# A change to a kernel

A Trainium2 kernel in raw Bass. Each change is traced through the code before it is run; then its result is given, and at the end why.

## The inputs

From the reference program:

~~~python
D_MODEL = 1024
BATCH = 1
SEQ = 512
DEPTH = 2
DEC_BATCH = 8
DEC_SEQ = 1
PAST_LEN = 256
PAGE_SIZE = 128
HEAD_DIM = 64
A_WIDTH = D_MODEL // 2
A_HEADS = A_WIDTH // HEAD_DIM
A_KV_HEADS = A_HEADS // 4
KV_WIDTH = A_KV_HEADS * HEAD_DIM
CMP_BLOCK = 32
CMP_STRIDE = CMP_BLOCK // 2
SEL_BLOCK = 64
SEL_TOP = 16
WINDOW = 512
FORCE_SCORE = 1.0e4
ROT_DIM = HEAD_DIM // 4
ROPE_THETA = 500000.0
B_WIDTH = D_MODEL // 4
CONV_W = 31
C_WIDTH = D_MODEL // 4
C_HEADS = C_WIDTH // HEAD_DIM
LORA_W = 32
LORA_A = 32
LORA_G = 64
RW_SPLITS = (C_WIDTH, C_WIDTH, C_WIDTH, LORA_W, LORA_A, LORA_G)
RW_COLS = sum(RW_SPLITS)
IN_SPLITS = (A_WIDTH,) + (KV_WIDTH,) * 6 + (3 * A_HEADS, B_WIDTH, B_WIDTH, RW_COLS)
IN_COLS = sum(IN_SPLITS)
D_FF = 11 * D_MODEL // 4
RMS_EPS = 1e-6
LN_EPS = 1e-5
GN_EPS = 64e-5
kernel_name = 'nsa_conv_rwkv7_hybrid_step'
~~~

The reference program's inputs, by name, type and shape:

~~~text
x_prompt: float32 [1, 512, 1024]
x_sample: float32 [8, 1, 1024]
cache_cmp_k: float32 [2, 20, 128, 2, 64]
cache_cmp_v: float32 [2, 20, 128, 2, 64]
cache_sel_k: float32 [2, 20, 128, 2, 64]
cache_sel_v: float32 [2, 20, 128, 2, 64]
cache_win_k: float32 [2, 8, 256, 2, 64]
cache_win_v: float32 [2, 8, 256, 2, 64]
state_conv: float32 [2, 8, 30, 256]
state_shift: float32 [2, 8, 896]
state_wkv: float32 [2, 8, 4, 64, 64]
page_table: int32 [8, 2]
w_in: float32 [2, 1024, 2712]
w_out: float32 [2, 1024, 1024]
norms: float32 [2, 6, 1024]
grp_norm: float32 [2, 1024]
ffn_gate: float32 [2, 2, 1024, 2816]
ffn_up: float32 [2, 2, 1024, 2816]
ffn_down: float32 [2, 2, 2816, 1024]
cmp_pe: float32 [2, 2, 32, 64]
cmp_w: float32 [2, 2, 2048, 64]
conv_w: float32 [2, 31, 256]
conv_b: float32 [2, 256]
conv_ln_g: float32 [2, 256]
conv_ln_b: float32 [2, 256]
conv_pw: float32 [2, 256, 256]
conv_pw_b: float32 [2, 256]
rw_mu: float32 [2, 896]
rw_w0: float32 [2, 256]
rw_w2: float32 [2, 32, 256]
rw_a0: float32 [2, 256]
rw_a2: float32 [2, 32, 256]
rw_g2: float32 [2, 64, 256]
rw_kk: float32 [2, 256]
rw_ka: float32 [2, 256]
rw_rk: float32 [2, 4, 64]
rw_ln_w: float32 [2, 256]
rw_ln_b: float32 [2, 256]
~~~

## The kernel

This version passes the check below. Parts that the changes do not touch are left out, as marked.

~~~python
# ... lines 1 to 6 stand in the diff
I32 = mybir.dt.int32
ALU = mybir.AluOpType
ACT = mybir.ActivationFunctionType
X = mybir.AxisListType.X
P = 128
DEPTH, D, SEQ, DEC = 2, 1024, 512, 8
TOK = SEQ + DEC
HALF = TOK // 2
KC = D // P
DFF = 2816
FC = DFF // P
HD = 64
NQ, NKV = 8, 2
QT = SEQ // P
PAST, PAGE = 256, 128
NPAGE = PAST // PAGE
CTX = PAST + 1
CB, CS = 32, 16
NCMP = (SEQ - CB) // CS + 1
NCMP_D = (CTX - CB) // CS + 1
XCOLS = SEQ + DEC * PAST
NWIN = (XCOLS + CB - CB) // CS + 1
CW = 31
CH = 64
NCH = SEQ // CH
RWC = 896
COL_ROWS = 512
N_ROWS = 6 * P + 3 * NQ
# ... lines 35 to 38 left out
C_ID, C_ONES, C_BONES, C_ROT, C_CAUS, C_CMPM, C_DMASK, C_LVL, C_LT1, C_STR, C_INC, C_I2, C_COS, C_SIN, C_EPS, C_END = (
    int(v) for v in np.cumsum([0, 128, 128, 128, 128, 128, QT * NCMP, DEC, 6 * HD, HD, HD, HD, HD, 40, 40, 8]))
def constants():
# ... lines 42 to 55 left out
    for t in range(QT):
# ... lines 57 to 85 left out
V_CW = 40
UK = 8
U_UP = (0, 100)
U_DN = (44, 144)
U_IN, U_OUT, U_END = 68, 90, 168
KE = 6
DN_K = ((0, 8), (8, 8), (16, 6))
MILESTONES = {
    "dve_stage": ("conv_ready", "c_centered", "c_scaled", "ob_ready", "lora_in", "conv_done", "kk_raw",
                  "vc_ready", "oacc_ready", "on_ready", "sd_new", "oD_ready", "attn_done",
                  "bonus_in", "g_centered", "oc_ready", "merged_ready"),
    "act_stage": ("c_act", "state_rows", "lora_act", "gates_ready", "w_ready", "oroot"),
    "pool_stage": ("wc_zero", "qz_ready"),
}
SIGNALS = (
    "act_stage act_step ah_ready akv_mm akv_out bonus_in bonus_mm bonus_used cg_sig cmean cmp_out const_in "
    "conv_in conv_state_out conv_state_t croot csq cvar de_ready decayed dm_ready do_ready dp_ready dpt_out "
    "dpt_ready ds_ready dve_stage dve_step dx_mm f_half f_out fa_out fb_mm fb_out fn_ready fq_ready froot fs_done "
    "gD_in gm_ready gmean gr_ready groot gsq gu_used gvar h_ready hh_out hi_ready hq_ready hroot hs_used kd_out "
    "kd_t kkroot kksq kkss kpage_in lo_ready lora_in lora_mm lora_out lora_w_in mat_mm mats_ready mh_ready "
    "ml_ready nat_full0 nat_full1 nat_full2 nat_full3 nm_ready norms_in o_mm o_out o_used odroot om_ready "
    "osq_ready oss_ready ot_ready p_exp p_used page_in pe_in pool_stage pool_step pt_a pt_d pt_ready pv_ready "
    "pw_in pw_ready qr_ready r_ready r_used recip rest_in rope_in rot_ready rot_used rows_st rw_in s_ready sd_in "
    "sg_ready skpage_in sq_added st_mm st_ready stack_out stack_t state_st state_t svpage_in swk_ready swk_t tap "
    "trans_mm u_ready unit_done ur_ready vc_t vec_in vec_t vn_ready vn_t vpage_in wc_in win_ready wkv_st wu_mm "
# ... lines 111 to 133 stand in the diff
    def up(self, name, k=1):
        self.n[name] = self.n.get(name, 0) + k
        return self.n[name]
    def at(self, name):
        return self.n.get(name, 0)
def trunk(nc, a, o):
    es = ExitStack()
    with es:
        def sb(name, shape, dt=F32):
            return es.enter_context(nc.sbuf_tensor(name, shape, dt))
        sems = {name: es.enter_context(nc.semaphore(name)) for name in SIGNALS}
        def S(name):
            return sems[name]
        reached = {}
        lay = [0]
        def at(name, n):
            return n + PER[name] * lay[0]
        def stage(name):
            group = next(g for g, names in MILESTONES.items() if name in names)
            return S(group), MILESTONES[group].index(name) + 1 + lay[0] * len(MILESTONES[group])
        def reach(name):
            sem, n = stage(name)
            group = next(g for g, names in MILESTONES.items() if name in names)
            n -= lay[0] * len(MILESTONES[group])
            assert reached.get(group, 0) == n - 1, f"{name} is out of order"
# ... lines 159 to 161 left out
        ps = es.enter_context(nc.psum_tensor("ps", [P, 8, 512], F32))
# ... lines 163 to 200 left out
        rows = fT[:, 0:5 * N_ROWS].rearrange("p (i n) -> p i n", n=N_ROWS)
# ... lines 202 to 247 left out
        def pe_out_end(pe, e, units):
            for h in range(2):
                for i, (u, m, k0, nk) in enumerate(units):
                    if h == 0:
                        pe.wait_ge(S("lo_ready"), count(u + 1, None))
                    for k in range(nk):
                        ins = pe_products(pe, u, k, 2 * (m % 2), h, actH, actL, k0 + k, False, i == 1 and k == nk - 1)
                    if h:
                        ins.then_inc(S("unit_done"), 1)
# ... lines 257 to 276 left out
        def pe_entry(pe, e, u0):
            for h in range(2):
                for k in range(KC):
                    pe.wait_ge(S("xl_ready"), 16 * e + 8 * h + k + 1)
                    for i in range(2 + h):
# ... lines 282 to 284 left out
                        if h and k == KC - 1:
                            ins.then_inc(S("unit_done"), 1)
# ... lines 287 to 295 left out
        def act_out_half(act, e, h):
# ... lines 297 to 305 left out
            else:
                act.wait_ge(S("unit_done"), U_END * ((e - 1) // 3) + U_DN[(e % 3) == 0] + 24)
# ... lines 308 to 399 left out
        def sp_slot(sp, u, j=None):
            if u + U_END * lay[0] >= 4 or j is not None:
                sp.wait_ge(S("unit_done"), count(u - 3, j))
                if j is not None:
                    sp.sem_inc(fence, 1)
        def sp_unit(sp, u, src, nk=UK, j=None):
            sp_slot(sp, u, j)
            sp.dma_start(nat[:, slot(u), 0:nk, :], src.rearrange("a (k p) n -> p (a k) n", p=P))\
# ... lines 408 to 413 left out
        def act_unit(act, u, nk=UK, j=None):
            act.wait_ge(S(f"nat_full{slot(u)}"), landed(u, j))
            act.activation(wH[:, slot(u), 0:nk, :], nat[:, slot(u), 0:nk, :], ACT.Copy).then_inc(S("hi_ready"), 1)
        def dve_unit(dve, u, nk=UK, j=None):
            dve.wait_ge(S("hi_ready"), count(u + 1, j))
            dve.tensor_tensor(wL[:, slot(u), 0:nk, :], nat[:, slot(u), 0:nk, :], wH[:, slot(u), 0:nk, :].bitcast(F32),
                              ALU.subtract).then_inc(S("lo_ready"), 1)
        def pe_unit(pe, u, bank, xh, xl, k0=0, nk=UK, first=True, last=True, j=None, wait_x=None):
            pe.wait_ge(S("lo_ready"), count(u + 1, j))
            for k in range(nk):
# ... lines 424 to 430 left out
                for h in range(2):
                    ins = pe.matmul(ps[:, bank + h, 0:HALF], wL[:, slot(u), k, :], x[:, half(h)], start=False,
                                    stop=last and k == nk - 1)
            ins.then_inc(S("unit_done"), 1)
        def dn_units(f):
            return [(U_DN[f] + 3 * m + n, m, k0, nk) for m in range(KC) for n, (k0, nk) in enumerate(DN_K)]
# ... lines 437 to 443 left out
        def sp_ffn(sp, l, f):
# ... lines 445 to 456 left out
            for u, m, k0, nk in dn_units(f):
                sp_unit(sp, u, a["ffn_down"][L, f, k0 * P:(k0 + nk) * P, m * P:(m + 1) * P], nk)
# ... lines 459 to 482 left out
        def dve_ffn(dve, f):
            def chunk(c, j=None):
                dve.wait_ge(S("unit_done"), count(U_UP[f] + 2 * c + 1, j))
# ... lines 486 to 490 left out
                dve.wait_ge(S("unit_done"), count(U_UP[f] + 2 * c + 2, j))
# ... lines 492 to 505 left out
        def pe_down(pe, e, f):
            pe.wait_ge(S("gu_used"), chunks(f, FC - 1, None))
            for u, m, k0, nk in dn_units(f)[:-2]:
                if m == 0 and k0 + nk == FC:
# ... lines 510 to 515 left out
                pe_unit(pe, u, 2 * (m % 2), actH, actL, k0, nk, k0 == 0, k0 + nk == FC)
            pe_out_end(pe, e, dn_units(f)[-2:])
        def dve_out(dve, e, f, link=None):
# ... lines 519 to 533 left out
        def act_out(act, e, f):
            units = [u for u, *_ in dn_units(f)]
            for m in range(KC):
# ... lines 537 to 541 left out
                act.wait_ge(S("unit_done"), count(u + 1, None))
# ... lines 543 to 547 left out
        xin = big[:, 0:QT * D].rearrange("p (i n) -> p i n", n=D)
        xin_d = big[0:DEC, QT * D:(QT + 1) * D]
# ... lines 550 to 729 left out
        def pe_turn(pe, first, last):
            for n in range(first, last):
                b = 4 + 2 * n if n < 2 else 2 * (n % 2)
                if n == 0:
                    pe.wait_ge(S("p_used"), at("p_used", 10))
                    pe.wait_ge(S("conv_state_out"), at("conv_state_out", 1))
                if n == 2:
                    pe.wait_ge(S("p_used"), at("p_used", NPROJ))
                if n >= 4:
                    pe.wait_ge(S("rot_used"), at("rot_used", n - 1))
                mm_tokens(pe, b, cst[:, C_ROT:C_ROT + P], proj[:, ROT_TILES[n], :], True, True)\
                    .then_inc(S("rot_ready"), 1)
        def pe_rows(pe, first, last):
            for i in range(first, last):
                m = P if i < QT else DEC
                b = 4 + 2 * (i % 2)
                if i == 0:
                    pe.wait_ge(S("p_used"), at("p_used", T_VW + 1))
                    pe.wait_ge(S("qr_ready"), at("qr_ready", 2))
                    pe.wait_ge(S("croot"), at("croot", 1))
                if i >= 2:
                    pe.wait_ge(S("r_used"), at("r_used", 2 * (i - 1)))
# ... lines 752 to 754 left out
                pe.transpose(ps[0:m, b + 1, 256:256 + 3 * NQ], proj[0:3 * NQ, T_GT, i * P:i * P + m],
                             ident[0:3 * NQ, 0:3 * NQ]).then_inc(S("r_ready"), 1)
        ROT_TILES = (T_KS, T_KW, T_Q, T_Q + 1, T_Q + 2, T_Q + 3)
        def act_project(act, T, link):
            for c in range(2, NPROJ):
                if c + 2 < NPROJ:
                    act_unit(act, U_IN + c + 2)
                if c == 3:
                    act.wait_ge(S("p_used"), at("p_used", 4))
                    act.activation(sg[:, :, :], proj[:, T_CG:T_CG + 2, :], ACT.Sigmoid).then_inc(S("cg_sig"), 1)
# ... lines 765 to 770 left out
            act_rows(act, 2, QT + 1)
        def dve_project_unit(dve, c):
            if 4 <= c + 2 < NPROJ:
                dve_unit(dve, U_IN + c + 2)
            dve.wait_ge(S("unit_done"), count(U_IN + c + 1, None))
            dve.tensor_tensor(halves(proj[:, c, :]), pair(2 * c if c < 4 else 2 * (c % 2)), halves(rstd[:, :]), ALU.mult)\
                .then_inc(S("p_used"), 1)
# ... lines 778 to 793 left out
        def act_rows(act, first, last):
            for i in range(first, last):
                m = P if i < QT else DEC
                b = 4 + 2 * (i % 2)
                act.wait_ge(S("r_ready"), at("r_ready", i + 1))
                act.activation(rows[0:m, i, 0:512], ps[0:m, b, :], ACT.Copy).then_inc(S("r_used"), 1)
                act.activation(rows[0:m, i, 512:N_ROWS], ps[0:m, b + 1, 0:N_ROWS - 512], ACT.Copy)\
                    .then_inc(S("r_used"), 1)
        def dve_rope(dve, T, link, first, last):
            for n in range(first, last):
                t = ROT_TILES[n]
                if n == 0:
                    dve.wait_ge(S("rope_in"), at("rope_in", 16))
                if n == 2:
                    dve.wait_ge(S("unit_done"), at("unit_done", U_IN + NPROJ))
                b = 4 + 2 * n if n < 2 else 2 * (n % 2)
                dst = proj[:, t, :] if n < 2 else qrT[:, n - 2, :]
                dve.wait_ge(S("rot_ready"), at("rot_ready", n + 1))
                dve.wait_ge(S("x_cos"), at("x_cos", n + 1))
                dve.tensor_tensor(halves(dst), pair(b), halves(rope[:, 1, :]), ALU.mult)\
                    .then_inc(S("rot_used"), 1)
                dve.wait_ge(S("rot_used"), at("rot_used", n + 1))
                dve.tensor_tensor(dst, dst, rtq[:, n % 2, :], ALU.add).then_inc(S("qr_ready"), 1)
            dve.wait_ge(S("qr_ready"), at("qr_ready", last))
        def pool_rope(pool, T, link):
            pool.wait_ge(S("rope_in"), at("rope_in", 16))
            pool.wait_ge(S("p_used"), at("p_used", 14))
            for n, t in enumerate(ROT_TILES):
                if n >= 2:
                    pool.wait_ge(S("qr_ready"), at("qr_ready", n - 1))
                pool.tensor_tensor(rtq[:, n % 2, :], proj[:, t, :], rope[:, 0, :], ALU.mult).then_inc(S("x_cos"), 1)
        def sp_rows_out(sp, T, l):
            L = slice(l, l + 1)
            names = ("cmp_k", "cmp_v", "sel_k", "sel_v", "win_k", "win_v")
            sp.wait_ge(S("r_used"), at("r_used", 2 * (QT + 1)))
            for n, name in enumerate(names):
                sp.dma_start(o[f"p_{name}"][L].rearrange("a b (i p) g d -> p (a b i) (g d)", p=P),
                             rows[:, 0:QT, n * P:(n + 1) * P]).then_inc(S("rows_st"), 16)
                if n < 4:
                    dst = o[f"s_{name}"][L].rearrange("a b t g d -> (a b t) (g d)")
                else:
                    dst = o[f"s_{name}"][L, :, PAST - 1].rearrange("a b g d -> (a b) (g d)")
                    src = a[f"cache_{name}"][L, :, 1:PAST].rearrange("a b t g d -> (a b) (t g d)")
                    sp.dma_start(o[f"s_{name}"][L, :, 0:PAST - 1].rearrange("a b t g d -> (a b) (t g d)"), src)\
                        .then_inc(S("rows_st"), 16)
                sp.dma_start(dst, rows[0:DEC, QT, n * P:(n + 1) * P]).then_inc(S("rows_st"), 16)
        def dve_conv_in(dve, T, link):
            dve.wait_ge(S("conv_state_t"), at("conv_state_t", 1))
            dve.tensor_copy(uD[:, :, :, 0:CW - 1].rearrange("p t b j -> p (t b) j"),
                            ps[:, 4, 0:480].rearrange("p (x j) -> p x j", j=CW - 1)).then_inc(S("conv_state_out"), 1)
            link(dve.memset(uP[:, :, 0:CW - 1], 0.0))
            dve.wait_ge(S("cg_sig"), at("cg_sig", 1))
            link(dve.tensor_tensor(uP[:, :, CW - 1:CW - 1 + SEQ], proj[:, T_CV:T_CV + 2, 0:SEQ], sg[:, :, 0:SEQ], ALU.mult))
            dve.tensor_tensor(uD[:, :, :, CW - 1], proj[:, T_CV:T_CV + 2, SEQ:TOK], sg[:, :, SEQ:TOK], ALU.mult)\
                .then_inc(S("u_ready"), 1)
            dve.wait_ge(S("u_ready"), at("u_ready", 1))
            dve.wait_ge(S("conv_state_out"), at("conv_state_out", 1))
        def dve_conv_taps(dve, T, first, last):
            for n in range(first, last):
# ... lines 853 to 855 left out
                if j == 0:
                    dve.tensor_scalar(cT[:, t, 0:SEQ], x, w, vec[:, V_CB + t:V_CB + t + 1], ALU.mult, ALU.add)\
                        .then_inc(S("tap"), 1)
                else:
                    dve.wait_ge(S("tap"), at("tap", n - 1))
                    dve.scalar_tensor_tensor(out=cT[:, t, 0:SEQ], in0=x, scalar=w, in1=cT[:, t, 0:SEQ],
                                             op0=ALU.mult, op1=ALU.add).then_inc(S("tap"), 1)
        def dve_conv_end(dve, T, link):
            dve.wait_ge(S("tap"), at("tap", 2 * CW))
# ... lines 865 to 872 left out
        def pe_conv_state(pe, T):
            pe.wait_ge(S("u_ready"), at("u_ready", 1))
            pe.wait_ge(*stage("ob_ready"))
            pe.wait_ge(S("rot_used"), at("rot_used", 6))
# ... lines 877 to 882 left out
            pe.wait_ge(S("pe_in"), at("pe_in", 64))
            for v in range(2):
                pe.transpose(ps[:, 0, 384 + v * CB:384 + (v + 1) * CB], peN[:, v, :], ident[0:CB, 0:CB])
            pe.wait_ge(S("rw_in"), at("rw_in", 16))
# ... lines 887 to 889 left out
            ins.then_inc(S("state_t"), 1)
        def act_conv_state(act, T, link):
            act.wait_ge(S("state_t"), at("state_t", 1))
# ... lines 893 to 899 left out
        def sp_state_out(sp, T, l):
            L = slice(l, l + 1)
            sp.wait_ge(*stage("state_rows"))
            for dst, src in ((o["p_conv"][L].rearrange("a b j n -> (a b j) n"), cout[0:CW - 1, 0:256]),
# ... lines 904 to 908 left out
                sp.dma_start(dst, src).then_inc(S("state_st"), 16)
        def dve_conv_centre(dve, T, link):
            dve.wait_ge(S("cmean"), at("cmean", 1))
# ... lines 912 to 916 left out
        def dve_conv_scale(dve, T, link):
            dve.wait_ge(S("croot"), at("croot", 1))
# ... lines 919 to 924 left out
        def dve_conv_bias(dve, T, link):
            dve.wait_ge(S("pw_ready"), at("pw_ready", 1))
# ... lines 927 to 931 left out
        def dve_conv_merge(dve, T, link):
            dve.wait_ge(S("croot"), at("croot", 2))
# ... lines 934 to 940 left out
        def act_conv_square(act, T, link):
            act.wait_ge(*stage("c_centered"))
            link(act.activation(sg[:, :, :], cT[:, :, :], ACT.Square))
            act.sem_inc(S("csq"), 1)
        def act_conv_root(act, T):
            act.wait_ge(S("cvar"), at("cvar", 1))
            act.activation(halves(cr[:, :]), pair(4), ACT.Sqrt, scale=1 / 256,
                           bias=cst[:, C_EPS + 1:C_EPS + 2]).then_inc(S("croot"), 1)
# ... lines 949 to 954 left out
        def act_conv_sum(act, T, link):
            act.wait_ge(*stage("ob_ready"))
            link(act.activation(sg[:, :, :], cT[:, :, :], ACT.Square))
            act.sem_inc(S("csq"), 1)
            act.wait_ge(S("cvar"), at("cvar", 2))
            act.activation(halves(cr[:, :]), pair(2), ACT.Sqrt, scale=1 / 256,
                           bias=cst[:, C_EPS:C_EPS + 1]).then_inc(S("croot"), 1)
        def pe_conv_mean(pe, T):
            pe.wait_ge(*stage("conv_ready"))
            pe.wait_ge(S("rot_used"), at("rot_used", 1))
            for t in range(2):
                ins = mm_tokens(pe, 4, ones, cT[:, t, :], t == 0, t == 1)
            ins.then_inc(S("cmean"), 1)
        def pe_conv_var(pe, T):
            pe.wait_ge(S("csq"), at("csq", 1))
            for t in range(2):
                ins = mm_tokens(pe, 4, ones, sg[:, t, :], t == 0, t == 1)
            ins.then_inc(S("cvar"), 1)
        def pe_conv_pw(pe, T):
            pe.wait_ge(S("pw_in"), at("pw_in", 16))
            pe.wait_ge(*stage("c_act"))
            pe.wait_ge(S("r_used"), at("r_used", 2 * (QT + 1)))
# ... lines 977 to 979 left out
            ins.then_inc(S("pw_ready"), 1)
        def pe_conv_sum(pe, T):
            pe.wait_ge(S("csq"), at("csq", 2))
            for t in range(2):
                ins = mm_tokens(pe, 2, ones, sg[:, t, :], t == 0, t == 1)
            ins.then_inc(S("cvar"), 1)
        NB = (XCOLS + CB) // CS
        xc = wks[:, 0:XCOLS + CB].rearrange("p (s n) -> p s n", n=NB)
        PT = wks[:, 2592:4640].rearrange("p (s g n) -> p s g n", s=2, g=2)
        kcmp = wks[:, 4640:4640 + NWIN]
        vcmp = wks[:, 4804:4804 + NWIN]
        vcr = wks[:, 0:P]
# ... lines 992 to 995 left out
        oacc = big[:, 0:QT * 512].rearrange("p (i n) -> p i n", n=512)
# ... lines 997 to 1026 left out
        def sp_compress_w(sp, T, l, v):
            if v == 0:
                sp.wait_ge(*stage("wc_zero"))
            else:
                sp.wait_ge(S("win_ready"), at("win_ready", 1))
            for g in range(2):
                sp.dma_start(wc[g * HD:(g + 1) * HD, :, g * HD:(g + 1) * HD], a["cmp_w"][slice(l, l + 1), v]
                             .rearrange("a (j d) e -> d (a j) e", d=HD)).then_inc(S("wc_in"), 16)
        def pool_compress_zero(pool, T, link):
            pool.wait_ge(S("unit_done"), at("unit_done", U_IN))
# ... lines 1037 to 1040 left out
        def pool_compress(pool, T, link):
            pool.wait_ge(S("unit_done"), at("unit_done", U_IN + NPROJ))
            for v in range(2):
                if v:
                    pool.wait_ge(S("win_ready"), at("win_ready", v))
                pool.tensor_copy(xc[:, :, 0:SEQ // CS], by_phase(proj[:, T_KC + v, 0:SEQ])).then_inc(S("xc_p"), 1)
                if v == 0:
                    pool.wait_ge(*stage("state_rows"))
                pool.tensor_copy(xc[:, :, XCOLS // CS:NB], by_phase(peT[:, v, :])).then_inc(S("xc_p"), 1)
        XB = (0, 1, 6, 7)
        def pe_compress_t(pe, T, v):
            if v == 0:
                pe.wait_ge(S("kpage_in"), at("kpage_in", DEC * NPAGE * 16))
                pe.wait_ge(*stage("state_rows"))
            else:
                pe.wait_ge(S("vpage_in"), at("vpage_in", DEC * NPAGE * 16))
                pe.wait_ge(S("xc_a"), at("xc_a", 1))
                pe.wait_ge(S("xc_d"), at("xc_d", 1))
            for x in range(DEC * NPAGE):
                ins = pe.transpose(ps[:, XB[x // 4], x % 4 * P:(x % 4 + 1) * P], (page_k, page_v)[v][:, x, :], ident)
            ins.then_inc(S("xc_t"), 1)
        def pe_compress(pe, T, v):
            pe.wait_ge(S("wc_in"), at("wc_in", 32 * (v + 1)))
            pe.wait_ge(*stage("ob_ready"))
            pe.wait_ge(S("xc_p"), at("xc_p", 2 * (v + 1)))
            pe.wait_ge(S("xc_a"), at("xc_a", v + 1))
            pe.wait_ge(S("xc_d"), at("xc_d", v + 1))
# ... lines 1068 to 1070 left out
            ins.then_inc(S("win_ready"), 1)
        def act_compress(act, T, link, v):
            act.wait_ge(S("xc_t"), at("xc_t", v + 1))
            if v:
                act.wait_ge(S("win_ready"), at("win_ready", v))
            for x in range(2):
                ins = act.activation(xc[:, :, 32 * (x + 1):32 * (x + 2)], by_phase(ps[:, x, :]), ACT.Copy)
            ins.then_inc(S("xc_a"), 1)
        def dve_compress_in(dve, T, v):
            dve.wait_ge(S("xc_t"), at("xc_t", v + 1))
            if v:
                dve.wait_ge(S("win_ready"), at("win_ready", v))
            for x in range(2):
                ins = dve.tensor_copy(xc[:, :, 32 * (x + 3):32 * (x + 4)], by_phase(ps[:, 6 + x, :]))
            ins.then_inc(S("xc_d"), 1)
        def dve_compress(dve, T, link, v):
            dve.wait_ge(S("win_ready"), at("win_ready", v + 1))
            link(dve.tensor_copy(cbias[:, v:v + 1], ps[:, 4 + v, NWIN - 1:NWIN]))
            link(dve.tensor_scalar((kcmp, vcmp)[v], ps[:, 4 + v, 0:NWIN], cbias[:, v:v + 1], None, ALU.add))
            dve.sem_inc(S("cmp_out"), 1)
        VB = (4, 5, 0)
        def pe_cmp_rows(pe, T):
            pe.wait_ge(S("cmp_out"), at("cmp_out", 2))
# ... lines 1094 to 1098 left out
            ins.then_inc(S("vc_t"), 1)
        def dve_cmp_rows(dve, T, link):
            dve.wait_ge(S("vc_t"), at("vc_t", 1))
            dve.tensor_copy(vcr[0:NCMP, :], ps[0:NCMP, VB[0], 0:P])
# ... lines 1103 to 1107 left out
        def act_gates(act, T, link):
            act.wait_ge(S("r_used"), at("r_used", 2 * (QT + 1)))
            act.activation(gates[:, 0:QT, :], rows[:, 0:QT, 768:792], ACT.Sigmoid)
            link(act.activation(gates[0:DEC, QT, :], rows[0:DEC, QT, 768:792], ACT.Sigmoid))
            act.sem_inc(reach("gates_ready"), 1)
        CMPB = 0
        def keys_of(i, br):
            return (NCMP, 1, NCMP) if br == CMPB else ((i + 1) * P, i + 1, P)
        def width_of(i, br):
            return P if br == CMPB else (128, 256, 512, 512)[i]
        UNITS = [(i, br, t) for i in range(QT) for br in range(3) for t in range(0, 4, 512 // width_of(i, br))]
        DONE = [max(n for n, v in enumerate(UNITS) if v[:2] == (k // 3, k % 3)) + 1 for k in range(3 * QT)]
        def heads_of(u):
            i, br, t0 = UNITS[u]
            w = width_of(i, br)
            return [(t0 + x, g, x * w) for x in range(512 // w) for g in range(2)]
        def pe_scores(pe, u):
            i, br, _ = UNITS[u]
            nk = keys_of(i, br)[0]
            q, k = (qT, kcmp) if br == CMPB else (qrT, kT[br - 1])
            if u >= 2:
                pe.wait_ge(S("p_exp"), at("p_exp", u - 1))
            if u == 1:
                pe.wait_ge(S("kkroot"), at("kkroot", 2))
            for t, g, c in heads_of(u):
                h = slice(g * HD, (g + 1) * HD)
                ins = pe.matmul(ps[:, 2 * (u % 2) + g, c:c + nk], q[h, t, i * P:(i + 1) * P], k[h, 0:nk],
                                start=True, stop=True)
            ins.then_inc(S("s_ready"), 1)
        def pe_prompt(pe, T):
            pe.wait_ge(*stage("vc_ready"))
            pe.wait_ge(S("qr_ready"), at("qr_ready", 6))
            pe_scores(pe, 0)
            pe_scores(pe, 1)
            for u, (i, br, t0) in enumerate(UNITS):
                nk, nt, kk = keys_of(i, br)
                pe.wait_ge(S("p_exp"), at("p_exp", u + 1))
                if u:
                    pe.wait_ge(S("pt_a"), at("pt_a", u))
                    pe.wait_ge(S("pt_d"), at("pt_d", u))
                for t, g, c in heads_of(u):
                    for n in range(nt):
                        ins = pe.transpose(ps[0:kk, 4 + g, c + n * P:c + (n + 1) * P],
                                           prob[:, u % 2, g, c + n * P:c + n * P + kk], ident)
# ... lines 1152 to 1170 stand in the diff
            act.wait_ge(S("nm_ready"), at("nm_ready", u + 1))
            if u >= 2:
                act.wait_ge(S("pt_ready"), at("pt_ready", u - 1))
            for t, g, c in heads_of(u):
                off = (i * 3 + br) * 8 + 2 * t + g
                n = 8 * (u % 2) + (g * 512 + c) // width_of(i, br)
                ins = act.activation(prob[:, u % 2, g, c:c + nk], ps[:, 2 * (u % 2) + g, c:c + nk], ACT.Exp,
                                     scale=SCALE, bias=negm[:, n:n + 1], accum_out=ssum[:, off:off + 1])
            ins.then_inc(S("p_exp"), 1)
        def turned(v, u):
            i, br, _ = UNITS[u]
            return v.rearrange("p (x w) -> p x w", w=width_of(i, br))[:, :, 0:keys_of(i, br)[1] * P]
        def act_prompt(act, T, link):
            act_exps(act, 0)
            for u, (i, br, _) in enumerate(UNITS):
                kk = keys_of(i, br)[2]
                if u + 1 < len(UNITS):
                    act_exps(act, u + 1)
                act.wait_ge(S("pt_ready"), at("pt_ready", u + 1))
                if u >= 2:
                    act.wait_ge(S("pv_ready"), at("pv_ready", u - 1))
                act.activation(turned(PT[0:kk, u % 2, 0, :], u), turned(ps[0:kk, 4, :], u), ACT.Copy)\
                    .then_inc(S("pt_a"), 1)
        def act_prompt_root(act, T, link):
            act.wait_ge(*stage("oacc_ready"))
            for i in range(QT):
# ... lines 1197 to 1200 left out
        def dve_softmax(dve, T, link, u):
            i, br, _ = UNITS[u]
            nk = keys_of(i, br)[0]
            w = width_of(i, br)
            b, m0 = 2 * (u % 2), 8 * (u % 2)
            dve.wait_ge(S("s_ready"), at("s_ready", u + 1))
            scores = ps[:, b:b + 2, :].rearrange("p b (x w) -> p (b x) w", w=w)
            nh = 1024 // w
            if br == CMPB:
                s, m = scores[:, :, 0:nk], cst[:, C_CMPM + i * NCMP:C_CMPM + (i + 1) * NCMP]
            else:
                s, m = scores[:, :, i * P:nk], cst[:, C_CAUS:C_CAUS + P]
            link(dve.tensor_tensor(s, s, m.unsqueeze(1).broadcast_to((P, nh, m.shape[1])), ALU.add))
            link(dve.tensor_reduce(mx[:, m0:m0 + nh], scores[:, :, 0:nk], X, ALU.max))
            dve.tensor_scalar(negm[:, m0:m0 + nh], mx[:, m0:m0 + nh], 0.1 * NEG, -SCALE, ALU.max, ALU.mult)\
                .then_inc(S("nm_ready"), 1)
        def dve_combine(dve, T, link, k):
            i, br = k // 3, k % 3
            dve.wait_ge(S("pv_ready"), at("pv_ready", DONE[k]))
            link(dve.tensor_scalar(coef, ssum[:, k * 8:k * 8 + 8], 1e-30, None, ALU.max))
            link(dve.reciprocal(coef, coef))
            c2 = coef.rearrange("p (t g) -> p t g", g=2)
            link(dve.tensor_tensor(c2, c2, gates[:, i, :].rearrange("p (g t r) -> p t g r", g=2, r=3)[:, :, :, br],
                                   ALU.mult))
            f = coef.unsqueeze(2).broadcast_to((P, NQ, HD))
            src = ps[:, 6 + k % 2, :].rearrange("p (h d) -> p h d", d=HD)
            dst = oacc[:, i, :] if br == 0 else otmp
            dve.tensor_tensor(dst.rearrange("p (h d) -> p h d", d=HD), src, f, ALU.mult).then_inc(S("o_used"), 1)
            dve.wait_ge(S("o_used"), at("o_used", k + 1))
            if br:
                link(dve.tensor_tensor(oacc[:, i, :], oacc[:, i, :], otmp, ALU.add))
        def dve_prompt(dve, T, link):
            dve_softmax(dve, T, link, 0)
            for u, (i, br, _) in enumerate(UNITS):
                kk = keys_of(i, br)[2]
                if u + 1 < len(UNITS):
                    dve_softmax(dve, T, link, u + 1)
                dve.wait_ge(S("pt_ready"), at("pt_ready", u + 1))
# ... lines 1239 to 1249 stand in the diff
            link(dve.reciprocal(osq, osq))
            for i in range(QT):
                link(dve.tensor_scalar(oacc[:, i, :], oacc[:, i, :], osq[:, i:i + 1], None, ALU.mult))
            dve.sem_inc(reach("on_ready"), 1)
            for t in range(4):
                dve.wait_ge(S("ot_ready"), at("ot_ready", t + 1))
                dve.tensor_scalar(merged[:, t, 0:SEQ], ps[:, t, :], vec[:, V_GRP + t:V_GRP + t + 1], None, ALU.mult)\
                    .then_inc(S("om_ready"), 1)
            dve.wait_ge(S("om_ready"), at("om_ready", 4))
        def pe_prompt_out(pe, T):
            pe.wait_ge(*stage("on_ready"))
            for t in range(4):
                for i in range(QT):
                    heads = oacc[:, i, t * P:(t + 1) * P]
                    ins = pe.transpose(ps[:, t, i * P:(i + 1) * P], heads, ident)
                ins.then_inc(S("ot_ready"), 1)
        def pool_qz(pool, T, link):
            pool.wait_ge(S("win_ready"), at("win_ready", 2))
            pool.wait_ge(S("qr_ready"), at("qr_ready", 6))
            link(pool.memset(wks[:, 1152:2176], 0.0))
            for n, q in enumerate((qT, qrT)):
                for g in range(2):
                    h = slice(g * HD, (g + 1) * HD)
                    dst = wks[h, 1152 + 512 * n:1152 + 512 * n + 576].rearrange("p (b x) -> p b x", x=72)
                    link(pool.tensor_copy(dst[:, :, 4 * g:4 * g + 4], q[h, :, SEQ:TOK].rearrange("p t b -> p b t")))
            pool.sem_inc(reach("qz_ready"), 1)
        def sp_decode_in(sp, T, l):
            def window(kind, dst):
                for n in range(2):
                    sp.dma_start(dst[:, 8 * n:8 * n + 8], a[f"cache_win_{kind}"][slice(l, l + 1), 4 * n:4 * n + 4]
                                 .rearrange("a b (n t) g d -> t (a b n) (g d)", t=P)).then_inc(S("wwin_in"), 16)
            sp.wait_ge(S("xc_t"), at("xc_t", 2))
            sp_pages(sp, l, ("sel_k",), (kpage,), "skpage_in")
            sp.wait_ge(*stage("gates_ready"))
            sp.dma_start(gD, gates[0:DEC, QT, :]).then_inc(S("gD_in"), 16)
            sp.wait_ge(S("pt_ready"), at("pt_ready", len(UNITS)))
            sp.wait_ge(*stage("qz_ready"))
            for m in range(2):
                sp.dma_start(sd[:, m * DEC:(m + 1) * DEC, :],
                             a["state_wkv"][slice(l, l + 1), :, 2 * m:2 * m + 2]
                             .rearrange("a b q v k -> (q v) (a b) k")).then_inc(S("sd_in"), 16)
            sp_pages(sp, l, ("sel_v",), (vdn,), "svpage_in")
            sp.wait_ge(S("pv_ready"), at("pv_ready", len(UNITS)))
            window("k", wkd)
            window("v", wvd)
        def pe_decode(pe, T):
            pe.wait_ge(*stage("qz_ready"))
            for br in range(3):
                n = br - 1
                if br == 1:
                    pe_prompt_out(pe, T)
                    pe.wait_ge(S("om_ready"), at("om_ready", 4))
                if br:
                    if br == 1:
                        pe.wait_ge(S("skpage_in"), at("skpage_in", DEC * NPAGE * 16))
                    else:
                        pe.wait_ge(S("wwin_in"), at("wwin_in", 64))
                    for x in range(4):
                        if x >= 2 or br == 2:
                            pe.wait_ge(S("kd_out"), at("kd_out", 4 * n + x - 1))
                        for y in range(4):
                            ins = pe.transpose(ps[:, x % 2, y * P:(y + 1) * P], (kpage, wkd)[n][:, 4 * x + y, :], ident)
                        ins.then_inc(S("kd_t"), 1)
                    pe.wait_ge(S("kd_out"), at("kd_out", 4 * (n + 1)))
# ... lines 1314 to 1324 left out
                ins.then_inc(S("ds_ready"), 1)
                pe_rw_decode(pe, T, 2 * br)
                pe.wait_ge(S("dp_ready"), at("dp_ready", br + 1))
# ... lines 1328 to 1333 left out
                ins.then_inc(S("dpt_ready"), 1)
                if br < 2:
                    pe_rw_decode(pe, T, 2 * br + 1)
                pe.wait_ge(S("dpt_out"), at("dpt_out", br + 1))
                if br == 1:
                    pe.wait_ge(S("svpage_in"), at("svpage_in", DEC * NPAGE * 16))
# ... lines 1340 to 1345 left out
                if br:
                    off = 384 if br == 1 else 640
                    ins = pe.matmul(ps[:, 7, 0:64], rows[0:DEC, QT, off:off + P], dPT[0:DEC, 2, :],
                                    start=False, stop=br == 2, skip_group_check=True)
                ins.then_inc(S("do_ready"), 1)
            pe.wait_ge(S("osq_ready"), at("osq_ready", 1))
            for t in range(4):
                ins = pe.matmul(ps[:, 6, 0:DEC], ones, oD2[:, t, :], start=t == 0, stop=t == 3)
            ins.then_inc(S("oss_ready"), 1)
        def act_decode(act, T, link):
            for br in range(3):
                if br == 1:
                    act_prompt_root(act, T, link)
                if br:
                    for x in range(4):
                        act.wait_ge(S("kd_t"), at("kd_t", 4 * (br - 1) + x + 1))
                        if x == 0 and br == 2:
                            act.wait_ge(S("ds_ready"), at("ds_ready", 2))
                        act.activation(kdT[:, x * 512:(x + 1) * 512], ps[:, x % 2, :], ACT.Copy)\
                            .then_inc(S("kd_out"), 1)
                act.wait_ge(S("dm_ready"), at("dm_ready", br + 1))
                nk = PAST + DEC if br else NCMP_D
                link(act.activation(dP[:, 0:nk], ps[0:64, 2, 0:nk], ACT.Exp, scale=SCALE, bias=dst_[:, 1:2],
                                    accum_out=dst_[:, 2:3]))
                act.sem_inc(S("de_ready"), 1)
            act.wait_ge(*stage("oD_ready"))
            act.activation(oD2, oD, ACT.Square).then_inc(S("osq_ready"), 1)
            act.wait_ge(S("oss_ready"), at("oss_ready", 1))
            act.activation(small[:, 0:DEC], ps[:, 6, 0:DEC], ACT.Sqrt, scale=1 / 512, bias=cst[:, C_EPS:C_EPS + 1])\
                .then_inc(S("odroot"), 1)
        def dve_decode(dve, T, link):
            dve_rw_spread(dve, T, link, 0)
            for br in range(3):
                nk = PAST + DEC if br else NCMP_D
# ... lines 1380 to 1383 left out
                dve.wait_ge(S("ds_ready"), at("ds_ready", br + 1))
# ... lines 1385 to 1387 left out
                link(dve.tensor_reduce(dst_[:, 0:1], ps[0:64, 2, 0:nk], X, ALU.max))
                link(dve.tensor_scalar(dst_[:, 1:2], dst_[:, 0:1], -SCALE, None, ALU.mult))
                dve.sem_inc(S("dm_ready"), 1)
                dve_rw_decode(dve, T, link, 2 * br)
                if br == 0:
                    dve.wait_ge(S("gD_in"), at("gD_in", 16))
                dve.wait_ge(S("de_ready"), at("de_ready", br + 1))
                link(dve.reciprocal(dst_[:, 3:4], dst_[:, 2:3]))
                link(dve.tensor_tensor(dst_[:, 3:4], dst_[:, 3:4], gD[:, br:br + 1], ALU.mult))
                link(dve.tensor_scalar(dP[:, 0:nk], dP[:, 0:nk], dst_[:, 3:4], None, ALU.mult))
                dve.sem_inc(S("dp_ready"), 1)
                dve.wait_ge(S("dpt_ready"), at("dpt_ready", br + 1))
# ... lines 1400 to 1404 left out
                dve.sem_inc(S("dpt_out"), 1)
                if br < 2:
                    dve_rw_decode(dve, T, link, 2 * br + 1)
            dve.wait_ge(S("do_ready"), at("do_ready", 3))
# ... lines 1409 to 1413 left out
            dve.wait_ge(S("odroot"), at("odroot", 1))
# ... lines 1415 to 1460 left out
        def sp_rwkv(sp, T, l):
            L = slice(l, l + 1)
            sp.wait_ge(S("rows_st"), at("rows_st", 16 * 14))
            sp.wait_ge(S("state_st"), at("state_st", 16 * 5))
            sp.wait_ge(*stage("sd_new"))
            for m in range(2):
                sp.dma_start(o["s_wkv"][L, :, 2 * m:2 * m + 2].rearrange("a b q v k -> (q v) (a b) k"),
                             sd[:, m * DEC:(m + 1) * DEC, :]).then_inc(S("wkv_st"), 16)
            sp.wait_ge(S("mat_mm"), at("mat_mm", 4))
            sp_wout(sp, l, 0, 2)
            for m in range(2):
                sp.wait_ge(S("swk_ready"), at("swk_ready", m + 1))
                sp.dma_start(o["p_wkv"][L, :, 2 * m:2 * m + 2].rearrange("a b q v k -> v (a b q) k"),
                             swk[:, m].rearrange("p (q k) -> p q k", q=2)).then_inc(S("wkv_st"), 16)
        def pe_lora(pe, T, first, last):
            pe.wait_ge(S("lora_w_in"), at("lora_w_in", 3 * 16))
            pe.wait_ge(*stage("lora_act"))
            pe.wait_ge(S("croot"), at("croot", 2))
            pe.wait_ge(S("xc_d"), at("xc_d", 2))
            for x in range(first, last):
                m, (r0, r1) = x // 3, ((0, 32), (32, 64), (64, 128))[x % 3]
                if x >= 2:
                    pe.wait_ge(S("lora_out"), at("lora_out", x - 1))
# ... lines 1484 to 1486 left out
                ins.then_inc(S("lora_mm"), 1)
        def pe_kk_norm(pe, T):
            for m in range(2):
                pe.wait_ge(S("kksq"), at("kksq", m + 1))
                pe.wait_ge(S("lora_out"), at("lora_out", 5 + m))
                mm_tokens(pe, 2 + 4 * m, bones, tt[:, m, :], True, True).then_inc(S("kkss"), 1)
# ... lines 1493 to 1497 left out
        def act_lora(act, T, link):
            act.wait_ge(*stage("conv_done"))
            for x in range(6):
                m = x // 3
                act.wait_ge(S("lora_mm"), at("lora_mm", x + 1))
                dst = halves((wdec, aa, gate)[x % 3][:, m, :])
                src = pair(2 + 4 * (x % 2))
                if x % 3 == 2:
                    act.activation(dst, src, ACT.Copy).then_inc(S("lora_out"), 1)
                else:
                    bias = (V_W0, V_A0)[x % 3] + m
                    act.activation(dst, src, ACT.Sigmoid, bias=vec[:, bias:bias + 1]).then_inc(S("lora_out"), 1)
            act.wait_ge(*stage("kk_raw"))
            for m in range(2):
                act.activation(tt[:, m, :], nkk[:, m, :], ACT.Square).then_inc(S("kksq"), 1)
            for m in range(2):
                act.wait_ge(S("kkss"), at("kkss", m + 1))
                act.activation(halves(tt[:, m, :]), pair(2 + 4 * m), ACT.Sqrt).then_inc(S("kkroot"), 1)
            act.wait_ge(S("lora_out"), at("lora_out", 6))
# ... lines 1517 to 1529 left out
        def dve_kk(dve, T, link):
            dve.wait_ge(S("state_st"), at("state_st", 5 * 16))
# ... lines 1532 to 1537 left out
        def dve_rw_keys(dve, T, link, part):
            if part == 0:
                dve.wait_ge(S("lora_out"), at("lora_out", 6))
# ... lines 1541 to 1546 left out
            elif part < 6:
                if part == 2:
                    dve.wait_ge(S("kkroot"), at("kkroot", 2))
# ... lines 1550 to 1567 left out
        def pe_rw_decode(pe, T, n):
            pe.wait_ge(S("z_ready"), at("z_ready", n + 1))
# ... lines 1570 to 1572 left out
            ins.then_inc(S("zb_ready"), 1)
        def dve_rw_spread(dve, T, link, n):
# ... lines 1575 to 1580 left out
            dve.sem_inc(S("z_ready"), 1)
        def dve_rw_decode(dve, T, link, n):
            dve.wait_ge(S("zb_ready"), at("zb_ready", n + 1))
            z = ps[:, 4:6, :].rearrange("p h (x k) -> p (h x) k", k=HD)
            if n == 0:
                dve.wait_ge(S("sd_in"), at("sd_in", 32))
# ... lines 1587 to 1607 left out
        def dve_rw_decay(dve, T, link):
            pc = pp[:, :, 0:SEQ].rearrange("p m (c t) -> p m c t", t=CH)
            for m in range(2):
# ... lines 1611 to 1620 left out
                dve.sem_inc(S("decayed"), 1)
# ... lines 1622 to 1624 left out
        def pe_rw_chunks(pe, T):
            for m in range(2):
                pe.wait_ge(S("decayed"), at("decayed", m + 1))
                srcs = (bh[:, m], kh[:, m], xm[:, 4 + m, 0:SEQ].rearrange("p (c t) -> p c t", t=CH), ar[:, m, :, 0, :])
                for n, v in enumerate(srcs):
                    if m:
                        pe.wait_ge(S("stack_out"), at("stack_out", n + 1))
# ... lines 1632 to 1634 left out
                    ins.then_inc(S("stack_t"), 1)
                for n, v in enumerate((bt, kt)):
                    if m:
                        pe.wait_ge(S("mats_ready"), at("mats_ready", n + 1))
# ... lines 1639 to 1642 left out
                    ins.then_inc(S("mat_mm"), 1)
            for n in range(6):
                for m in range(2):
                    if n == 0:
                        pe.wait_ge(S("mats_ready"), at("mats_ready", 2 * m + 1))
                        pe.wait_ge(S("stack_out"), at("stack_out", 5 + m))
                    else:
                        pe.wait_ge(S("x_ready"), at("x_ready", 2 * (n - 1) + m + 1))
# ... lines 1651 to 1654 left out
                    ins.then_inc(S("y_mm"), 1)
                if n == 0:
                    pe.wait_ge(S("mats_ready"), at("mats_ready", 4))
                    pe.wait_ge(S("stack_out"), at("stack_out", 8))
                    for m in range(2):
# ... lines 1660 to 1663 left out
                        ins.then_inc(S("akv_mm"), 1)
                    continue
                for m in range(2):
                    pe.wait_ge(S("y_masked"), at("y_masked", 2 * n + m + 1))
# ... lines 1668 to 1773 left out
                        dve.tensor_tensor(xi[:, m], yy[:, m], bc4(i2, NCH), ALU.add).then_inc(S("x_ready"), 1)
# ... lines 1775 to 1784 left out
                    dve.tensor_tensor(xT[:, m], xT[:, m], dxT, ALU.add).then_inc(S("x_ready"), 1)
# ... lines 1786 to 1832 left out
            act.sem_inc(S("gsq"), 1)
# ... lines 1834 to 1839 left out
            act.sem_inc(S("groot"), 1)
# ... lines 1841 to 1847 left out
            act.sem_inc(S("gsq"), 1)
# ... lines 1849 to 1945 left out
                tile(m, 0).then_inc(S("fb_mm"), 1)
            tile(6, 1).then_inc(S("fb_mm"), 1)
            pe_out_sums(pe, e, 0)
            tile(7, 1).then_inc(S("unit_done"), 1)
# ... lines 1950 to 2143 left out
~~~

## The check

Each version is built for the chip and then run in the instruction-level simulator with its race detector on. The run must end, and the outputs must be finite and agree with the reference within bounds. A version can fail by a data race, a semaphore race, a deadlock, NaN or inf, wrong values, a read of memory that it has not written, or a refusal by the build. The simulator fills memory that was never written with NaN and refuses most reads of bytes that still belong to an earlier tile.

## Change 1, to the kernel above

~~~diff
--- before.py
+++ after.py
@@ -1,6 +1,7 @@
 from contextlib import ExitStack
 import concourse.bass as bass
 from concourse import mybir
+import collections
 import numpy as np
 F32 = mybir.dt.float32
 F32R = mybir.dt.float32r
@@ -111,23 +112,7 @@
     "wu_out wu_out_d wwin_in x_cos x_dec_out x_in x_ready x_rows_out x_t xc_a xc_d xc_p xc_t xh_ready xl_ready "
     "y_masked y_mm y_out y_st y_t z_ready zb_ready "
 ).split()
-PER = {
-    "act_step": 18, "akv_mm": 2, "akv_out": 2, "bonus_mm": 1, "bonus_used": 1, "cg_sig": 1, "cmean": 1, "cmp_out": 2,
-    "conv_in": 32, "conv_state_out": 1, "conv_state_t": 1, "croot": 2, "csq": 2, "cvar": 2, "de_ready": 3,
-    "decayed": 2, "dm_ready": 3, "do_ready": 3, "dp_ready": 3, "dpt_out": 3, "dpt_ready": 3, "ds_ready": 3,
-    "dve_step": 226, "dx_mm": 10, "fa_out": 8, "fb_mm": 8, "gD_in": 16, "gmean": 1, "groot": 2, "gsq": 2, "gvar": 2,
-    "hh_out": 2, "kd_out": 8, "kd_t": 8, "kkroot": 2, "kksq": 2, "kkss": 2, "kpage_in": 256, "lora_mm": 6,
-    "lora_out": 6, "lora_w_in": 48, "mat_mm": 4, "mats_ready": 4, "mh_ready": 8, "ml_ready": 8, "nm_ready": 26,
-    "o_mm": 2, "o_out": 2, "o_used": 12, "odroot": 1, "om_ready": 4, "osq_ready": 1, "oss_ready": 1, "ot_ready": 4,
-    "p_exp": 26, "p_used": 22, "pe_in": 64, "pool_step": 6, "pt_a": 26, "pt_d": 26, "pt_ready": 26, "pv_ready": 26,
-    "pw_in": 16, "pw_ready": 1, "qr_ready": 6, "r_ready": 5, "r_used": 10, "rope_in": 16, "rot_ready": 6,
-    "rot_used": 6, "rows_st": 224, "rw_in": 16, "s_ready": 26, "sd_in": 32, "skpage_in": 256, "st_mm": 14,
-    "st_ready": 16, "stack_out": 8, "stack_t": 8, "state_st": 80, "state_t": 1, "svpage_in": 256, "swk_ready": 2,
-    "swk_t": 2, "tap": 62, "trans_mm": 2, "u_ready": 1, "unit_done": 168, "vc_t": 1, "vec_in": 256, "vec_t": 1,
-    "vpage_in": 256, "wc_in": 64, "win_ready": 2, "wkv_st": 64, "wu_mm": 2, "wu_out": 1, "wu_out_d": 1, "wwin_in": 64,
-    "x_cos": 6, "x_ready": 12, "xc_a": 2, "xc_d": 2, "xc_p": 4, "xc_t": 2, "y_masked": 12, "y_mm": 12, "z_ready": 5,
-    "zb_ready": 5,
-}
+PER = collections.defaultdict(int)
 class Tally:
     def __init__(self):
         self.n = {}
@@ -1152,19 +1137,25 @@
                 ins.then_inc(S("pt_ready"), 1)
                 if u + 2 < len(UNITS):
                     pe_scores(pe, u + 2)
-                pe.wait_ge(S("pt_a"), at("pt_a", u + 1))
-                pe.wait_ge(S("pt_d"), at("pt_d", u + 1))
-                k = 3 * i + br
-                if t0 == 0 and k >= 2:
-                    pe.wait_ge(S("o_used"), at("o_used", k - 1))
-                for t, g, c in heads_of(u):
-                    h = 2 * t + g
-                    for n in range(nt):
-                        v = vcr[0:kk] if br == CMPB else rows[:, n, 384 if br == 1 else 640:][:, 0:P]
-                        ins = pe.matmul(ps[:, 6 + k % 2, h * HD:(h + 1) * HD],
-                                        PT[0:kk, u % 2, g, c + n * P:c + (n + 1) * P],
-                                        v[:, g * HD:(g + 1) * HD], start=n == 0, stop=n == nt - 1)
-                ins.then_inc(S("pv_ready"), 1)
+                if u:
+                    pe_values(pe, u - 1)
+            pe_values(pe, len(UNITS) - 1)
+        def pe_values(pe, u):
+            i, br, t0 = UNITS[u]
+            nk, nt, kk = keys_of(i, br)
+            pe.wait_ge(S("pt_a"), at("pt_a", u + 1))
+            pe.wait_ge(S("pt_d"), at("pt_d", u + 1))
+            k = 3 * i + br
+            if t0 == 0 and k >= 2:
+                pe.wait_ge(S("o_used"), at("o_used", k - 1))
+            for t, g, c in heads_of(u):
+                h = 2 * t + g
+                for n in range(nt):
+                    v = vcr[0:kk] if br == CMPB else rows[:, n, 384 if br == 1 else 640:][:, 0:P]
+                    ins = pe.matmul(ps[:, 6 + k % 2, h * HD:(h + 1) * HD],
+                                    PT[0:kk, u % 2, g, c + n * P:c + (n + 1) * P],
+                                    v[:, g * HD:(g + 1) * HD], start=n == 0, stop=n == nt - 1)
+            ins.then_inc(S("pv_ready"), 1)
         def act_exps(act, u):
             i, br, _ = UNITS[u]
             nk = keys_of(i, br)[0]
@@ -1239,11 +1230,13 @@
                 if u >= 2:
                     dve.wait_ge(S("pv_ready"), at("pv_ready", u - 1))
                 dve.tensor_copy(turned(PT[0:kk, u % 2, 1, :], u), turned(ps[0:kk, 5, :], u)).then_inc(S("pt_d"), 1)
-                if u in DONE:
-                    dve_combine(dve, T, link, DONE.index(u))
+                if u - 1 in DONE:
+                    dve_combine(dve, T, link, DONE.index(u - 1))
                 if RW_KEY_UNIT <= u < RW_KEY_UNIT + RW_KEY_PARTS:
                     dve_rw_keys(dve, T, link, u - RW_KEY_UNIT)
-            dve_combine(dve, T, link, 3 * QT - 1)
+            for k in range(3 * QT):
+                if DONE[k] > len(UNITS) - 2:
+                    dve_combine(dve, T, link, k)
             dve.sem_inc(reach("oacc_ready"), 1)
         def dve_prompt_out(dve, T, link):
             dve.wait_ge(*stage("oroot"))
~~~

### Trace

1. The diff, hunk by hunk.
 - Imports: adds `import collections`.
 - `PER`: the table of per-layer semaphore totals becomes `collections.defaultdict(int)`. Every count that `at(name, n)` forms is touched.
 - `pe_prompt`: the value matmuls of unit u move into `pe_values`, called as `pe_values(pe, u - 1)` in trip u and once more after the loop. Touched: `PT[u % 2]`, PSUM banks 6 and 7, and `pt_a`, `pt_d`, `o_used`, `pv_ready`.
 - `dve_prompt`: `dve_combine` moves one trip later, and a tail loop handles what remains. Touched: banks 6 and 7, `coef`, `oacc`, `otmp`, `o_used`.

2. Unit list. A unit holds 512 // width heads of each g. i=0 gives 1+1+1 units, i=1 gives 1+2+2, i=2 gives 1+4+4 and i=3 gives 1+4+4, so 26 in all. `DONE` is [1,2,3,4,6,8,9,13,17,18,22,26]. The old table's `p_exp: 26` and `o_used: 12` agree with this.

3. Is `pv_ready` still incremented once per unit and in order? Trip 0 issues no values. Trip 1 issues values(0), trip 13 issues values(12), trip 25 issues values(24), and the tail call issues values(25). That is 26 increments in unit order.

4. Can `PT` be overwritten before values reads it? In trip u>=2, ACT and DVE wait for `pv_ready` >= u-1, which means values(u-2) has completed. That unit used the same half u % 2. For u=2 it is values(0), issued in PE trip 1. For u=25 it is values(23), issued in PE trip 24. In the other direction, values(u) waits for `pt_a` and `pt_d` >= u+1. Both directions are guarded in layer 0.

5. Banks 4 and 5: before the transposes of trip u, PE still waits for `pt_a` and `pt_d` >= u. The moved wait inside values(u-1) asks for the same u, so it adds nothing new. Scores go to banks 0..3 after `p_exp` >= u-1, as before.

6. Is every combine issued exactly once? `u - 1 in DONE` fires at u = 2,3,4,5,7,9,10,14,18,19,23. These are k = 0..10. The tail condition `DONE[k] > 24` selects only k=11, where DONE is 26. Twelve combines come out in order, matching `dve.wait_ge(S("o_used"), at("o_used", k + 1))`.

7. Could the later combine deadlock PE? The first unit v of group k equals DONE[k-1]. values(v) is issued in PE trip v+1 and needs combine(k-2), which DVE issues at trip DONE[k-2]+1 <= v.
 - k=2: values(2) in PE trip 3 needs combine(0) in DVE trip 2. That combine needs `pv_ready` 1, from PE trip 1.
 - k=7: values(9) in PE trip 10 needs combine(5) at DVE trip 9, with `pv_ready` 8 from PE trip 8.
 - k=11: values(22) in trip 23 needs combine(9) at DVE trip 19.
 DVE trip v otherwise needs of PE `s_ready` v+2 (PE trip v-1), `pt_ready` v+1 (PE trip v) and, for v >= 2, `pv_ready` v-1 (PE trip v-1). No cycle appears among these.

8. Banks 6 and 7: group k writes bank 6 + k % 2 only after combine(k-2) has incremented `o_used`. combine(k) reads that bank while PE may write the other one. The `t0 == 0` condition guards the first unit of each group, and PE writes land in issue order. No bank collision in layer 0.

9. Is anything ordered by `pt_ready` 26 alone? `sp_decode_in` starts the `sd` and `sel_v` loads after it. Formerly values(24) preceded the trip-25 transposes on PE; now only values(23) does. The placement of `sd` and `vdn` is left out, so this stays undecided.

10. New name: `pe_values` is a closure of `trunk`, defined after `pe_prompt` but before any call from an engine program. `UNITS`, `vcr`, `rows` and `PT` are in the same scope. This resolves.

11. Now `PER`. The reader is `return n + PER[name] * lay[0]`. A missing key in the defaultdict gives 0, so `at(name, n)` returns n whatever `lay[0]` is. Is `lay[0]` ever nonzero? DEPTH is 2. `stage` adds `lay[0] * len(MILESTONES[group])` and `sp_slot` tests `u + U_END * lay[0] >= 4`, so layers share semaphores and the counts continue from one layer to the next. No printed line clears a semaphore or fills `PER`. The assignment to `lay[0]` and any use of `PER` in the tail are left out.

12. Real numbers for the second layer. After layer 0, `p_exp`, `pt_a`, `pt_d`, `s_ready`, `nm_ready` and `pv_ready` stand at 26 and `o_used` at 12. The passing version waited for 27 and up in layer 1. The new one waits for 1..26, all met already.
 - PE: `pe.wait_ge(S("p_exp"), at("p_exp", u + 1))` at u=0 asks for 1 and passes at 26. PE transposes `prob[:, 0]` while ACT may still be writing it.
 - ACT: `nm_ready` >= 1 and DVE: `s_ready` >= 1 also pass at once. ACT's Exp reads banks 0 and 1 while PE writes the scores and DVE adds the mask. That is also a bank conflict between engines.

13. Earlier in layer 1: `pe_turn` at n=0 waits for `p_used` >= 10, where the old value was 32. The counter already holds 22. PE's rotation matmul reads `proj[:, T_KS, :]`, which DVE's `dve_project_unit` rewrites in that layer. The `p_used` wait in `pe_turn` no longer carries a layer offset. `act_rows` likewise waits for `r_ready` >= 1 with 5 present, then reads banks that PE is filling.

14. Could milestones or `unit_done` order everything anyway? `stage` keeps its offset, but its milestones are few. Between softmax units only `at` counts exist, so the PE, ACT and DVE handshakes inside `pe_prompt` have no other ordering. Too-low thresholds release waits early and cannot block them, so a hang is not the natural outcome. Wrong numbers would follow, but the race detector sees the unordered accesses first.

15. Weighing. The pipelining of the value matmuls holds on its printed lines, with only the unseen placement of `sd` and `vdn` open. The emptied `PER` removes the second layer's offset from every `at` wait, on every schedule. An unseen assertion over `PER` could refuse the build, and a semaphore-race report is a lesser possibility. The forecast is a data race in the second layer, around `proj` and its PSUM banks or a neighbouring handshake.

Verdict before the run: it fails with a data race (chance of passing: 4 in 100).

### Result

The version failed with a data race.

~~~text
RaceCondition: Single-core race (core 0)
READ(big_62) without proper synchronization with prior op WRITE(big_62) which is DVE instruction #402, but this READ is only synchronized with DVE instructions through #400.
Prior Instruction I-19300 : DVE TensorScalarPtr out=[dt.float32@big_62_set+9784:[[11440, 128], [1, 520]]] in=[dt.float32@mix_63_set+1560:[[11440, 128], [1, 520]], dt.float32@vec_set+28:[[104, 128], [1, 1]], -1] op0=AluOpType.mult reverse0=False op1=AluOpType.mult reverse1=False apply_transpose=False is_tensor_scalar_addr=False is_scalar_tensor_tensor=False is_tensor_tensor_scan=False negate_second_output=False  update:S[dve_step]++1
Current Instruction I-22303 :  PL TensorTensor wait:S[p_used]>=14 out=[dt.float32@sq_set:[[1040, 128], [1, 520]]] in=[dt.float32@mix_63_set+3640:[[11440, 128], [1, 520]], dt.float32@big_62_set+9964:[[11440, 128], [1, 520]]] op=AluOpType.mult  update:S[x_cos]++1
~~~

## Trying a fix

Steps 11 and 13 found the emptied `PER`. Pool's read of `big_62` (`I-22303`) is `pool_rope`'s multiply: it waits for `p_used` >= 14, where layer 1 needs 14 + 22 = 36, so DVE #402's write stays unordered. The per-layer totals must return for every name.

~~~diff
--- before.py
+++ after.py
@@ -113,5 +113,21 @@
     "y_masked y_mm y_out y_st y_t z_ready zb_ready "
 ).split()
-PER = collections.defaultdict(int)
+PER = {
+    "act_step": 18, "akv_mm": 2, "akv_out": 2, "bonus_mm": 1, "bonus_used": 1, "cg_sig": 1, "cmean": 1, "cmp_out": 2,
+    "conv_in": 32, "conv_state_out": 1, "conv_state_t": 1, "croot": 2, "csq": 2, "cvar": 2, "de_ready": 3,
+    "decayed": 2, "dm_ready": 3, "do_ready": 3, "dp_ready": 3, "dpt_out": 3, "dpt_ready": 3, "ds_ready": 3,
+    "dve_step": 226, "dx_mm": 10, "fa_out": 8, "fb_mm": 8, "gD_in": 16, "gmean": 1, "groot": 2, "gsq": 2, "gvar": 2,
+    "hh_out": 2, "kd_out": 8, "kd_t": 8, "kkroot": 2, "kksq": 2, "kkss": 2, "kpage_in": 256, "lora_mm": 6,
+    "lora_out": 6, "lora_w_in": 48, "mat_mm": 4, "mats_ready": 4, "mh_ready": 8, "ml_ready": 8, "nm_ready": 26,
+    "o_mm": 2, "o_out": 2, "o_used": 12, "odroot": 1, "om_ready": 4, "osq_ready": 1, "oss_ready": 1, "ot_ready": 4,
+    "p_exp": 26, "p_used": 22, "pe_in": 64, "pool_step": 6, "pt_a": 26, "pt_d": 26, "pt_ready": 26, "pv_ready": 26,
+    "pw_in": 16, "pw_ready": 1, "qr_ready": 6, "r_ready": 5, "r_used": 10, "rope_in": 16, "rot_ready": 6,
+    "rot_used": 6, "rows_st": 224, "rw_in": 16, "s_ready": 26, "sd_in": 32, "skpage_in": 256, "st_mm": 14,
+    "st_ready": 16, "stack_out": 8, "stack_t": 8, "state_st": 80, "state_t": 1, "svpage_in": 256, "swk_ready": 2,
+    "swk_t": 2, "tap": 62, "trans_mm": 2, "u_ready": 1, "unit_done": 168, "vc_t": 1, "vec_in": 256, "vec_t": 1,
+    "vpage_in": 256, "wc_in": 64, "win_ready": 2, "wkv_st": 64, "wu_mm": 2, "wu_out": 1, "wu_out_d": 1, "wwin_in": 64,
+    "x_cos": 6, "x_ready": 12, "xc_a": 2, "xc_d": 2, "xc_p": 4, "xc_t": 2, "y_masked": 12, "y_mm": 12, "z_ready": 5,
+    "zb_ready": 5,
+}
 class Tally:
     def __init__(self):
~~~

Every `at` threshold regains its layer offset. The moved value matmuls and combines keep their totals: 26 `pv_ready`, 12 `o_used`, and the same number of linked DVE instructions, so the old table fits. The remaining risk is step 9: `pt_ready` 26 no longer implies values(24), and the places of `sd` and `vdn` are not printed. Their early wait suggests that they reuse `prob` rather than `PT`, so a pass is likely. Chance of passing: 86 in 100.

The patched version passed the check.

The run confirms that the restored table cures the fault; the patched version was not run on a chip. It adds no order beyond what the old counts gave, and keeps `pe_values` and the later combine. It gives up only the `defaultdict`, and `import collections` is now unused and could go. The forecast's placement of `sd` and `vdn` over `prob` is a guess at left-out lines, which the pass does not prove.

## Why change 1 failed

The semaphores keep counting across layers, so a wait in layer 1 has to ask for layer 0's total plus its own count. The rule comes from `return n + PER[name] * lay[0]`, and with the old table `rope_in` was awaited at 32 in layer 1, not at 16. The lines that set `lay[0]` are left out. That the reported read belongs to layer 1 is inferred: the patch restores only `PER`, which changes no threshold while `lay[0]` is 0, and the report is gone. A chip would be harmed too (not run): the Trainium skill, in "Trainium Architecture — The Big Picture", says that the engines run in parallel and synchronize only through semaphores, so Pool could take stale or foreign bytes as the rope table.

The trace in hindsight. The forecast was right. Steps 11 and 12 decided it. Step 13 picked `pe_turn` and step 15 "around `proj` and its PSUM banks"; the reported pair is the `rope` bytes read in `pool_rope`, the same cause at another wait. The unit list, `DONE`, the combine trips and 32 for `p_used` all recount. Step 14's claim that only `at` counts order the softmax units leans on `link`, whose body is left out. The patched version keeps `pe_values` and the later combine, so steps 3 to 8 stand in the simulator, and the open doubt of step 9 about `sd` and `vdn` raised no report there.

To carry over. When a table of per-layer semaphore totals is replaced by a default, compute a second-layer threshold and compare it with what the first layer leaves in the counter; a default of 0 makes such waits already met.
